# A change to a kernel

A Trainium2 kernel in raw Bass. Each change is traced through the code before it is run; then its result is given, and at the end why.

## The inputs

From the reference program:

~~~python
D_MODEL = 1024
BATCH = 1
SEQ = 512
DEPTH = 1
DEC_BATCH = 8
DEC_SEQ = 16
PAST_LEN = 512
CHUNK = 64
N_HEADS = 8
HEAD_DIM = 64
ATTN_WIDTH = N_HEADS * HEAD_DIM
CONV_WIDTH = 512
CONV_K = 3
Q_BLOCK = 128
N_GROUPS = 4
EXPERTS_PER_GROUP = 4
N_EXPERTS = N_GROUPS * EXPERTS_PER_GROUP
TOP_K = 2
D_EXPERT = 512
PLE_DIM = 256
EPS = 1e-6
IN_SIZES = (ATTN_WIDTH, ATTN_WIDTH, ATTN_WIDTH, CONV_WIDTH, CONV_WIDTH, CONV_WIDTH, D_MODEL, D_MODEL)
IN_TOTAL = sum(IN_SIZES)
kernel_name = "stickbreak_shortconv_hmoe_stream_step"
_drawn_inputs = setup_inputs
def setup_inputs(seed: int = 0) -> dict:
    key = jax.random.key(seed)
    ks = jax.random.split(key, 32)
    def nrm(k, shape, scale=1.0):
        return jax.random.normal(k, shape, jnp.float32) * scale
    L = DEPTH
    return {
        'x_prompt': nrm(ks[0], (BATCH, SEQ, D_MODEL)),
        'x_sample': nrm(ks[1], (DEC_BATCH, DEC_SEQ, D_MODEL)),
        'cache_k': nrm(ks[2], (L, DEC_BATCH, PAST_LEN, N_HEADS, HEAD_DIM)),
        'cache_v': nrm(ks[3], (L, DEC_BATCH, PAST_LEN, N_HEADS, HEAD_DIM)),
        'state_conv': nrm(ks[4], (L, DEC_BATCH, CONV_K - 1, CONV_WIDTH)),
        'p_prompt': nrm(ks[5], (L, BATCH, SEQ, PLE_DIM)),
        'p_sample': nrm(ks[6], (L, DEC_BATCH, DEC_SEQ, PLE_DIM)),
        'ln_mix': 1.0 + nrm(ks[7], (L, D_MODEL), 0.05),
        'w_in': nrm(ks[8], (L, D_MODEL, IN_TOTAL), D_MODEL ** -0.5),
        'q_norm': 1.0 + nrm(ks[9], (L, HEAD_DIM), 0.05),
        'k_norm': 1.0 + nrm(ks[10], (L, HEAD_DIM), 0.05),
        'conv_w': nrm(ks[11], (L, CONV_K, CONV_WIDTH), CONV_K ** -0.5),
        'w_attn_branch': nrm(ks[12], (L, ATTN_WIDTH, D_MODEL), ATTN_WIDTH ** -0.5),
        'w_conv_branch': nrm(ks[13], (L, CONV_WIDTH, D_MODEL), CONV_WIDTH ** -0.5),
        'w_out': nrm(ks[14], (L, D_MODEL, D_MODEL), D_MODEL ** -0.5),
        'ln_ffn': 1.0 + nrm(ks[15], (L, D_MODEL), 0.05),
        'w_router_group': nrm(ks[16], (L, D_MODEL, N_GROUPS), D_MODEL ** -0.5),
        'b_router_group': nrm(ks[17], (L, N_GROUPS), 0.01),
        'w_router_expert': nrm(ks[18], (L, D_MODEL, N_EXPERTS), D_MODEL ** -0.5),
        'b_router_expert': nrm(ks[19], (L, N_EXPERTS), 0.01),
        'w_exp_gate': nrm(ks[20], (L, N_EXPERTS, D_MODEL, D_EXPERT), D_MODEL ** -0.5),
        'w_exp_up': nrm(ks[21], (L, N_EXPERTS, D_MODEL, D_EXPERT), D_MODEL ** -0.5),
        'w_exp_down': nrm(ks[22], (L, N_EXPERTS, D_EXPERT, D_MODEL), D_EXPERT ** -0.5),
        'ln_ple': 1.0 + nrm(ks[23], (L, D_MODEL), 0.05),
        'w_ple_gate': nrm(ks[24], (L, D_MODEL, D_MODEL), D_MODEL ** -0.5),
        'w_ple_proj': nrm(ks[25], (L, PLE_DIM, D_MODEL), PLE_DIM ** -0.5),
    }
def setup_inputs(seed=0):
    import zlib
    import numpy as np
    out = dict(_drawn_inputs(seed))
    spreads = {}
    factors = {'q_norm': 4.24, 'b_router_group': 11.064, 'b_router_expert': 5.901, 'ln_ple': 7.294}
    for name, (base, spread) in spreads.items():
        noise = np.random.default_rng([zlib.crc32(name.encode()), seed]).standard_normal(out[name].shape)
        drawn = base * np.exp(spread * noise) if base else spread * noise
        out[name] = __import__('jax').numpy.asarray(drawn.astype(out[name].dtype))
    for name, factor in factors.items():
        out[name] = (out[name] * factor).astype(out[name].dtype)
    return out
~~~

## The kernel

This version passes the check below. Parts that the changes do not touch are left out, as marked.

~~~python
from contextlib import ExitStack
import numpy as np
import concourse.bass as bass
from concourse import mybir
F32, F32R, BF16, I32 = mybir.dt.float32, mybir.dt.float32r, mybir.dt.bfloat16, mybir.dt.int32
ACT, ALU, AX = mybir.ActivationFunctionType, mybir.AluOpType, mybir.AxisListType
P = 128
D = 1024
KD = D // P
TP, B, TS = 512, 8, 16
T = TP + B * TS
NT = T // P
# ... lines 13 to 19 left out
NE = NG * EG
# ... lines 21 to 32 left out
U_P, U_M = U_D + KD, U_D + KD + 2
# ... lines 34 to 36 left out
NSTREAM = 12
U_G = U_M + NE * NSTREAM
G_X, G_STATE, G_QK, G_CONV, G_PLE, G_R, G_F = 0, 10, 11, 21, 22, 27, 37
class Unit:
    def __init__(self, c, stride=0, k=0):
        self.c, self.stride, self.k, self.slot = c, stride, k, c % RING
        v = c - U_M
        self.deep = v >= RING or stride == NSTREAM
        if not self.deep:
            self.raw, self.turn = c % RING, c // RING + 1
            return
        self.raw, self.turn = v % NSTREAM, v // NSTREAM + 1
        if self.raw < RING:
            self.raw = (U_M + self.raw) % RING
            self.turn += len(range(self.raw, U_M, RING))
        elif v >= NE * NSTREAM:
            self.raw += 4
    def plus(self, n):
        return Unit(self.c + n, self.stride, self.k)
    def count(self, less=0):
        return (self.c + 1 - less) + self.stride * self.k
    def loaded(self):
        return 16 * self.turn + 16 * (self.stride // (NSTREAM if self.deep else RING)) * self.k
    def split_before(self):
        if not self.deep:
            return self.count(RING)
        return self.count(NSTREAM - 4 if self.c >= U_G + 4 else NSTREAM)
    def mm(self, less=0):
        return 5 * (self.c + 1 - less) + 5 * self.stride * self.k
    def half(self, h):
        return 5 * self.c + (2, 5)[h] + 5 * self.stride * self.k
def program(nc, I, O):
    ctx = ExitStack()
    with ctx:
# ... lines 71 to 98 left out
        before = sb("before", [P, P], BF16)
# ... lines 100 to 154 left out
        HT = Region(2 * KD * T * 4)
# ... lines 156 to 187 left out
        xe, xh, xl, si, hm, mh, ml, y = HT.lay(
            ("xe", [P, 2, D], F32), ("xh", [P, KD, P], F32R), ("xl", [P, KD, P], F32R), ("si", [P, FE], F32),
            ("hm", [P, FE], F32), ("mh", [P, FE // P, P], F32R), ("ml", [P, FE // P, P], F32R), ("y", [P, 2, D], F32))
# ... lines 191 to 216 left out
        s_hi = sem("weights_hi")
        s_lo = sem("weights_lo")
# ... lines 219 to 292 left out
        s_hm = sem("hidden")
# ... lines 294 to 325 left out
        def load_unit(sp, u, src):
            if u.c >= RING:
                sp.wait_ge(s_lo, u.split_before())
            sp.dma_start(raws[u.raw], src).then_inc(s_raw[u.raw], 16)
        def load_columns(sp, u, w, j):
            nk = w.shape[0] // P
            src = w.rearrange("(k p) (j c) -> p k j c", p=P, c=P)[:, :, bass.ds(j, 1)].rearrange("p k o c -> p k (o c)")
            sp.wait_ge(s_lo, u.split_before())
# ... lines 334 to 338 left out
        def split_hi(act, u, short=False):
            act.wait_ge(s_raw[u.raw], u.loaded())
            if u.c >= RING:
                act.wait_ge(s_mm, u.mm(RING))
            nc.scalar.activation(part(whi[:, u.slot], short), part(raws[u.raw], short), ACT.Copy).then_inc(s_hi, 1)
        def split_lo(dve, u, short=False):
            dve.wait_ge(s_hi, u.count())
            nc.vector.tensor_tensor(out=part(wlo[:, u.slot], short), in0=part(raws[u.raw], short),
                                    in1=part(whi[:, u.slot], short).bitcast(F32), op=ALU.subtract).then_inc(s_lo, 1)
        def gate_hi(act, i):
            u = Unit(U_G + i)
# ... lines 350 to 357 left out
        def gate_lo(dve, i):
            u = Unit(U_G + i)
            dve.wait_ge(s_hi, u.count())
# ... lines 361 to 364 left out
            ins.then_inc(s_lo, 1)
# ... lines 366 to 383 left out
        def halves(n):
            first = n + sum(1 for m in range(n) if m % 4 == 3 or m in (2, 6))
            after = 1 if n % 4 == 3 or n in (2, 6, 16) else 0
            return [first], [first + 1] * after
        def half_rows(h):
            return slice(h * HALF, (h + 1) * HALF)
        def three(pe, out, a_hi, a_lo, b_hi, b_lo, first, last):
            pe.matmul(out, a_hi, b_hi, start=first, stop=False, skip_group_check=True)
# ... lines 392 to 404 left out
        def _(sp):
# ... lines 406 to 421 left out
            def conv_block(c):
                load_columns(sp, gate_unit(c), w_in, 8 * KW + number(c))
                load_columns(sp, gate_unit(c).plus(1), flat("w_conv_branch"), number(c))
            def attn_block(c):
                load_columns(sp, gate_unit(c), w_in, 6 * KW - KD + number(c))
                load_columns(sp, gate_unit(c).plus(1), flat("w_attn_branch"), number(c) - KD)
# ... lines 428 to 470 left out
            sp.wait_ge(s_mm, gate_unit(B - 1).plus(1).mm())
# ... lines 472 to 479 left out
            for n in range(2):
                load_unit(sp, Unit(u), rows(flat("w_ple_proj"), 0, n * W))
                u += 1
            assert u == U_M
            gup = [I[n].rearrange("o e (p q) f -> p (o e) (q f)", p=P) for n in ("w_exp_gate", "w_exp_up")]
            dwn = I["w_exp_down"].rearrange("o e (p q) f -> p (o e) (q f)", p=P)
            def gate_up_src(e, j):
                return gup[j // 4][:, bass.ds(e, 1), 2 * W * (j % 4):2 * W * (j % 4 + 1)].rearrange("p o c -> p (o c)")
            def down_src(e, j):
                return dwn[:, bass.ds(e, 1), D * j:D * (j + 1)].rearrange("p o c -> p (o c)")
            def load_rows(u, src):
                sp.wait_ge(s_lo, u.split_before())
                sp.dma_start(raws[u.raw].rearrange("p a c -> p (a c)"), src).then_inc(s_raw[u.raw], 16)
            sp.wait_ge(s_hn, 2 * NT)
            for j in range(4):
                load_rows(Unit(U_M + j), gate_up_src(0, j))
            sp.wait_ge(s_rt, 1)
            for j in range(4, 8):
                load_rows(Unit(U_M + j), gate_up_src(0, j))
            sp.wait_ge(s_sq, 2 * NT)
            for j in range(2):
                load_rows(Unit(U_M + 8 + j), down_src(0, j))
            sp.wait_ge(s_mm, 5 * (U_P + 2))
            for j in range(2):
                load_rows(Unit(U_M + 10 + j), gate_up_src(1, j))
            sp.wait_ge(s_scat, 16 * 2 * NT)
            sp.dma_start(xe[:, 1], Xd[C:2 * C, :]).then_inc(s_xe[1], 16)
            sp.wait_ge(s_xt, 2)
            sp.dma_start(xe[:, 0], Xd[2 * C:3 * C, :]).then_inc(s_xe[0], 16)
            for j in range(2, 8):
                load_rows(Unit(U_M + 10 + j), gate_up_src(1, j))
            for j in range(2, 4):
                load_rows(Unit(U_M + 16 + j), down_src(0, j))
            for j in range(4):
                load_rows(Unit(U_M + 20 + j), gate_up_src(2, j))
            def expert_loads(e, par, rows_next=True):
                if rows_next:
                    sp.wait_ge(s_xt, 2 * e)
                    sp.dma_start(xe[:, 1 - par], Xd[bass.ds((e + 1) * C, C), :]).then_inc(s_xe[1 - par], 16)
                for j in range(4, 8):
                    load_rows(Unit(U_M - 4 + j, NSTREAM, e), gate_up_src(e, j))
                for j in range(4):
                    load_rows(Unit(U_M + 4 + j, NSTREAM, e), down_src(e - 1, j))
                if rows_next:
                    for j in range(4):
                        load_rows(Unit(U_M + 8 + j, NSTREAM, e), gate_up_src(e + 1, j))
            with sp.Fori(0, NE // 2 - 2) as i:
# ... lines 527 to 533 stand in the diff
                load_unit(sp, Unit(U_G + i), rows(flat("w_ple_gate"), 2 * i, 0))
            sp.wait_ge(s_flag, 1)
            over = sp.value_load(flag[0:1, 0:1], min_val=0, max_val=1)
            with sp.If(over > 0):
                sp.wait_ge(s_scatv, 16 * 2 * NT)
                sp.wait_ge(s_lo, Unit(U_G - 1).count())
                with sp.Fori(0, NE) as e:
                    with sp.Fori(0, OV_TILES) as o:
                        n = e * OV_TILES + o
                        sp.wait_ge(s_o_act, 3 * n + 3)
                        sp.dma_start(xe[:, 0], Xd[bass.ds(NE * C + n * P, P), :]).then_inc(s_o_x, 16)
                        for j in range(12):
                            if j >= RING:
                                sp.wait_ge(s_o_pe, 14 * n + j - 2)
                            sp.dma_start(raws[8 + j % RING].rearrange("p a c -> p (a c)"),
                                         gate_up_src(e, j) if j < 8 else down_src(e, j - 8)).then_inc(s_o_raw[j % RING], 16)
                sp.wait_ge(s_o_act, 3 * NE * OV_TILES + 3)
            for i in range(4, 8):
                load_unit(sp, Unit(U_G + i), rows(flat("w_ple_gate"), 2 * (i - 4), W))
            for i in range(2 * NT):
                n, t = i // NT, i % NT
                dst = (O[0].rearrange("o (t p) d -> p (o t) d", p=P)[:, t] if t < NT - 1
                       else O[1].rearrange("b s d -> (b s) d"))
                sp.wait_ge(s_eo, i + 1)
                sp.dma_start(dst[:, n * W:(n + 1) * W], eo[:, i % 4]).then_inc(s_out[i % 4], 16)
            for i in range(4):
                sp.wait_ge(s_out[i], 16 * len(range(i, 2 * NT, 4)))
            sp.wait_ge(s_ko[0], 16 * 2)
            sp.wait_ge(s_ko[1], 16 * 3)
            sp.wait_ge(s_vout, 16 * NT)
            sp.wait_ge(s_ncvo, 32)
        @block.gpsimd
        def _(pool):
            pl_ = nc.gpsimd
            for tile, value in ((ident, 0.0), (identb, 0.0), (diagmask, 0.0), (before, 1.0), (onesb, 1.0), (ones1, 1.0),
                                (mhalf, -0.5), (zero, 0.0), (spread, 0.0), (newmask, 0.0), (earlier, 1.0)):
                pl_.memset(tile[:], value).then_inc(s_made, 1)
            pl_.iota(eidx[:], pattern=[[1, NE]], base=0, channel_multiplier=0,
                     allow_small_or_imprecise_dtypes=True).then_inc(s_made, 1)
            pl_.iota(eidxc[:], pattern=[[C, NE]], base=0, channel_multiplier=0,
                     allow_small_or_imprecise_dtypes=True).then_inc(s_made, 1)
            pl_.iota(places[:], pattern=[[1, C]], base=0, channel_multiplier=0,
                     allow_small_or_imprecise_dtypes=True).then_inc(s_made, 1)
            pl_.iota(nowhere[:], pattern=[[P, 2], [2 * P, NT]], base=NOWHERE, channel_multiplier=1,
                     allow_small_or_imprecise_dtypes=True).then_inc(s_made, 1)
            pool.wait_ge(s_made, 15)
            pl_.affine_select(out=earlier[:], in_=earlier[:], compare_op=ALU.is_gt, fill=0.0, base=0,
# ... lines 581 to 647 left out
            pool.wait_ge(s_free, F_CC + 4 * KW)
            pl_.tensor_copy(cpk[:, :, 0:2], up[:, :, TP:TP + 2]).then_inc(s_cpk, 1)
            for j in range(KW):
                pl_.tensor_copy(cpk[:, j, 2:].rearrange("p (b s) -> p b s", s=2), us[:, j, :, TS:TS + 2]).then_inc(s_cpk, 1)
            pool.wait_ge(s_trf, G_CONV + 1)
            pool.dma_start(O[4].rearrange("o b j c -> (o b j) c"), ncv[0:2]).then_inc(s_ncvo, 16)
            pool.dma_start(O[7].rearrange("o b j c -> (o b j) c"), ncv[2:]).then_inc(s_ncvo, 16)
            pool.wait_ge(s_av, NSTEP)
            pool.wait_ge(s_vout, 16 * NT)
            pl_.memset(vn[:], 0.0)
            pl_.memset(an_t[:], 0.0)
            pl_.memset(beta[:, PAST + TS:], 0.0).then_inc(s_pad, 1)
            for t in range(NT):
                row_rms(NT + t)
            def scatter(slots, done):
                for t in range(NT):
                    for k in range(2):
                        pool.indirect_dma_start(out=Xd[:, :], out_offset=bass.IndirectOffsetOnAxis(
                            ap=slots[:, k, t:t + 1], axis=0), in_=h2[:, t, :], in_offset=None).then_inc(done, 16)
            pool.wait_ge(s_zero, 16 * NE)
            pool.wait_ge(s_slotm, 1)
            scatter(slotm, s_scat)
            pool.wait_ge(s_flag, 1)
            over = pool.value_load(flag[0:1, 0:1], min_val=0, max_val=1)
            pool.wait_ge(s_slot, 1)
            with pool.If(over > 0):
                with pool.Fori(0, NE * OV_TILES) as o:
                    pool.dma_start(Xd[bass.ds(NE * C + o * P, P), :].rearrange("r (a b) -> r a b", b=P),
                                   zero[:, None, :].to_broadcast([P, D // P, P])).then_inc(s_zero, 16)
                pool.wait_ge(s_zero, 16 * (NE + NE * OV_TILES))
                scatter(slotv, s_scatv)
                pool.wait_ge(s_scatv, 16 * 2 * NT)
            def store_y(e, par):
                pool.wait_ge(s_y, 2 * e + 2)
                pool.dma_start(Yd[bass.ds(e * C, C), :], y[:, par]).then_inc(s_yo[par], 16)
            with pool.Fori(0, NE // 2 - 1) as i:
                store_y(2 * i, 0)
                store_y(2 * i + 1, 1)
            store_y(NE - 2, 0)
            with pool.If(over > 0):
                pl_.tensor_tensor(free_[0:1], ones1[0:1], ones1[0:1], ALU.add).then_inc(s_o_free, 1)
                with pool.Fori(0, NE * OV_TILES) as o:
                    pool.wait_ge(s_o_act, 3 * o + 6)
                    pool.dma_start(Yd[bass.ds(NE * C + o * P, P), :], y[:, 0]).then_inc(s_o_st, 16)
                    pool.wait_ge(s_o_st, 16 * o + 16)
                    pl_.tensor_tensor(free_[0:1], ones1[0:1], ones1[0:1], ALU.add).then_inc(s_o_free, 1)
            pool.wait_ge(s_yo[0], 16 * NE // 2)
            pool.wait_ge(s_yo[1], 16 * (NE // 2 - 1))
            pool.wait_ge(s_yz, 16)
            pool.wait_ge(s_lo, Unit(U_G - 5).count())
            def gather(i, n_rows):
                if i >= NYG:
                    pool.wait_ge(s_yu, added(i - NYG))
                pool.indirect_dma_start(out=yg[:, i % NYG, :], out_offset=None, in_=Yd[0:n_rows, :],
                                        in_offset=bass.IndirectOffsetOnAxis(ap=slot[:, i % 2, i // 2:i // 2 + 1], axis=0)
                                        ).then_inc(s_yg[i % NYG], 16)
            def gather_all(n_rows):
                for i in range(2 * NT):
                    gather(i, n_rows)
                for t in range(NT):
                    row_rms(2 * NT + t)
            at_step = step[0]
            with pool.If(over > 0):
                gather_all(NE * C + NE * OV_TILES * P)
            step[0] = at_step
            with pool.Else():
                gather_all(NE * C)
        @block.scalar
        def _(act):
            sc = nc.scalar
            hi = lambda u: split_hi(act, Unit(u))
            def square(i, out, wait_sem, value):
                act.wait_ge(wait_sem, value)
                if i % NT:
                    act.wait_ge(s_sq, i)
                sc.activation(out[:, :], x[:, i % NT], ACT.Square, accum_out=ss[:, i:i + 1]).then_inc(s_sq, 1)
            def norm_hi(g, t, half):
                act.wait_ge(s_tr, g + 1)
                sc.activation(hh[:, 4 * half:4 * half + 4, t * P:(t + 1) * P],
                              ring_bank(g)[:, :].rearrange("p (k t) -> p k t", k=4), ACT.Copy).then_inc(s_trh, 1)
            def x_hi(t):
                for half in range(2):
                    norm_hi(G_X + 2 * t + half, t, half)
            def rows_out(c, t):
                n = c * NT + t
                act.wait_ge(s_mm, tile_done(4 * c, t, c < 2))
                if c < 2:
                    if n >= 2:
                        act.wait_ge(s_qn1, n - 1)
                    sc.activation(zb[:, n % 2], bank[t][:, :], ACT.Copy).then_inc(s_free, 1)
                else:
                    act.wait_ge(s_trf, G_STATE + 1)
                    sc.activation(v[:, t], bank[t][:, :], ACT.Copy).then_inc(s_free, 1)
            def x_square(t):
                square(t, junk, s_x[t], 16)
            x_square(0)
            hi(0)
            x_hi(0)
            hi(1)
# ... lines 747 to 775 left out
            def conv_scalar(k):
# ... lines 777 to 782 left out
                if h == 1 and c == 2:
                    split_hi(act, Unit(U_C + j), j % 2 == 1)
# ... lines 785 to 806 left out
            for n in range(NSTEP + 1):
# ... lines 808 to 814 left out
                first, after = halves(n)
                for k in first:
# ... lines 817 to 849 left out
            for b in range(B):
# ... lines 851 to 858 left out
                split_hi(act, gate_unit(b + 2))
                split_hi(act, gate_unit(b + 2).plus(1), True)
# ... lines 861 to 865 left out
            split_hi(act, gate_unit(10))
            split_hi(act, gate_unit(10).plus(1), True)
            def block_gates(c):
                gate(c, 0)
                gate(c, 1)
                split_hi(act, gate_unit(later(c, 2)))
                split_hi(act, gate_unit(later(c, 2)).plus(1), True)
# ... lines 873 to 922 left out
            def hidden_hi(e, mh=mh):
                act.wait_ge(s_ht, e + 1)
                sc.activation(mh[:, :, :], bank[6][:, :].rearrange("p (k t) -> p k t", k=4), ACT.Copy).then_inc(s_hth, 1)
            def out_rows(n, e, par, turn, unit):
                act.wait_ge(s_mm, unit.half(n))
                act.wait_ge(s_yo[par], 16 * turn)
                sc.activation(y[:, par, n * W:(n + 1) * W], bank[2 + n][:, :], ACT.Copy).then_inc(s_y, 1)
            rows_hi(0)
            for t in range(3, NT):
                ple_out(1, t)
            hi(U_P + 5)
            for j in range(4, 8):
                hi(U_M + j)
            silu(0, Unit(U_M + 3))
            for j in range(8, 11):
                hi(U_M + j)
            act.wait_ge(s_gt, 1)
            sc.activation(places_t[:, 0:4 * P], bank[2][:, :], ACT.Copy).then_inc(s_g, 1)
            sc.activation(places_t[:, 4 * P:], bank[3][:, 0:P], ACT.Copy).then_inc(s_g, 1)
            hidden_hi(0)
            hi(U_M + 11)
            hi(U_M + 12)
            rows_hi(1)
            hi(U_M + 13)
            def last_hi(n):
                act.wait_ge(s_mm, Unit(U_G - 1).half(n))
                sc.activation(yh[:, n], bank[n][:, :], ACT.Copy).then_inc(s_yh, 1)
            def expert_scalar(e, par, turn):
                u = lambda j: Unit(U_M - 4 + j, NSTREAM, e)
                for j in range(4, 8):
                    split_hi(act, u(j))
                hidden_hi(e - 1)
                silu(e, u(3))
                for j in range(8, 12):
                    split_hi(act, u(j))
                rows_hi(e + 1)
                split_hi(act, u(12))
                split_hi(act, u(13))
                out_rows(0, e - 1, 1 - par, turn, u(11))
                split_hi(act, u(14))
                split_hi(act, u(15))
                out_rows(1, e - 1, 1 - par, turn, u(11))
            for j in range(14, 18):
                hi(U_M + j)
            silu(1, Unit(U_M + 13))
            for j in range(18, 22):
                hi(U_M + j)
            rows_hi(2)
            hi(U_M + 22)
            hi(U_M + 23)
            out_rows(0, 0, 0, 0, Unit(U_M + 19))
            out_rows(1, 0, 0, 0, Unit(U_M + 19))
            expert_scalar(2, 0, 0)
            with act.Fori(1, NE // 2 - 1) as i:
# ... lines 977 to 993 stand in the diff
            last_hi(1)
            gate_hi(act, 3)
            act.wait_ge(s_flag, 1)
            over = act.value_load(flag[0:1, 0:1], min_val=0, max_val=1)
            with act.If(over > 0):
                act.wait_ge(s_yo[0], 16 * NE // 2)
                act.wait_ge(s_hm, NE)
                sc.activation(si[:, 0:1], ss[:, 0:1], ACT.Copy).then_inc(s_o_act, 3)
                act.wait_ge(s_o_act, 3)
                with act.Fori(0, NE * OV_TILES) as o:
                    act.wait_ge(s_o_pe, 14 * o + 5)
                    sc.activation(si[:, :], bank[0][:, :], ACT.Silu).then_inc(s_o_act, 1)
                    act.wait_ge(s_o_free, o + 1)
                    act.wait_ge(s_o_pe, 14 * o + 14)
                    for n in range(2):
                        sc.activation(y[:, 0, n * W:(n + 1) * W], bank[2 + n][:, :], ACT.Copy).then_inc(s_o_act, 1)
            def gates(n, t):
                i = n * NT + t
                act.wait_ge(s_mm, tile_done(U_G + 4 * n, t, n == 0))
                act.wait_ge(s_r, 2 * NT + t + 1)
                if i >= 4:
                    act.wait_ge(s_out[i % 4], 16 * (i // 4))
                sc.activation(eo[:, i % 4], bank[t][:, :], ACT.Sigmoid, scale=rr[:, 2 * NT + t:2 * NT + t + 1]
                              ).then_inc(s_free, 1)
            for t in range(NT):
                if t >= 2:
                    gates(0, t - 2)
                for half in range(2):
                    norm_hi(G_F + 2 * t + half, t, half)
                square(2 * NT + t, junk3, s_yu, 4 * t + 4)
            gates(0, NT - 2)
            for i in range(4, 7):
                gate_hi(act, i)
            gates(0, NT - 1)
            gate_hi(act, 7)
            for t in range(NT):
                gates(1, t)
        @block.vector
        def _(dve):
            ve = nc.vector
            lo = lambda u: split_lo(dve, Unit(u))
            step = [0]
            def link(ins):
                step[0] += 1
                ins.then_inc(s_vc, 1)
                dve.wait_ge(s_vc, step[0])
# ... lines 1040 to 1165 left out
            def conv_vector_rest(k):
# ... lines 1167 to 1175 left out
                else:
                    split_lo(dve, Unit(U_C + j), j % 2 == 1)
# ... lines 1178 to 1197 left out
            for n in range(NSTEP + 1):
# ... lines 1199 to 1202 left out
                first, after = halves(n)
                for k in first:
# ... lines 1205 to 1207 left out
                for k in first:
# ... lines 1209 to 1244 left out
            def gated(c, h, out):
                dve.wait_ge(s_gate, 2 * number(c) + 2)
                dve.wait_ge(s_mm, gate_unit(c).plus(1).half(h))
# ... lines 1248 to 1258 left out
            for b in range(B):
# ... lines 1260 to 1269 left out
                split_lo(dve, gate_unit(b + 2))
                if b:
                    kept(b - 1, (b - 1) % 2)
                split_lo(dve, gate_unit(b + 2).plus(1), True)
# ... lines 1274 to 1287 left out
            def merged_block(c):
                split_lo(dve, gate_unit(later(c, 2)))
                merged(c)
                split_lo(dve, gate_unit(later(c, 2)).plus(1), True)
# ... lines 1292 to 1415 left out
            ve.tensor_scalar(flag[0:1, 0:1], bank[7][0:1, 0:1], 1.0, None, ALU.min).then_inc(s_flag, 1)
            def rows_lo(e):
                for half in range(2):
                    dve.wait_ge(s_xh, 2 * e + half + 1)
                    tt(xl[:, 4 * half:4 * half + 4], bank[4 + half][:, :].rearrange("p (k t) -> p k t", k=4),
                       xh[:, 4 * half:4 * half + 4].bitcast(F32), ALU.subtract).then_inc(s_xl, 1)
            def hidden(e, last_up_unit):
                dve.wait_ge(s_mm, last_up_unit.mm())
                dve.wait_ge(s_si, e + 1)
                dve.wait_ge(s_ht, e)
                tt(hm[:, :], bank[1][:, :], si[:, :], ALU.mult).then_inc(s_hm, 1)
            def hidden_lo(e, mh=mh, ml=ml):
                dve.wait_ge(s_hth, e + 1)
                tt(ml[:, :, :], bank[6][:, :].rearrange("p (k t) -> p k t", k=4), mh[:, :, :].bitcast(F32),
                   ALU.subtract).then_inc(s_htl, 1)
            rows_lo(0)
            for j in range(3, 11):
                lo(U_M + j)
            hidden(0, Unit(U_M + 7))
            hidden_lo(0)
            lo(U_M + 11)
            lo(U_M + 12)
            rows_lo(1)
            lo(U_M + 13)
            def last_lo(n):
                dve.wait_ge(s_yh, n + 1)
                tt(yl[:, n], bank[n][:, :], yh[:, n].bitcast(F32), ALU.subtract).then_inc(s_yl, 1)
            def expert_vector(e):
                u = lambda j: Unit(U_M - 4 + j, NSTREAM, e)
                for j in range(4, 8):
                    split_lo(dve, u(j))
                hidden_lo(e - 1)
                for j in range(8, 11):
                    split_lo(dve, u(j))
                hidden(e, u(7))
                split_lo(dve, u(11))
                rows_lo(e + 1)
                for j in range(12, 16):
                    split_lo(dve, u(j))
            for j in range(14, 21):
                lo(U_M + j)
            hidden(1, Unit(U_M + 17))
            lo(U_M + 21)
            rows_lo(2)
            lo(U_M + 22)
            lo(U_M + 23)
# ... lines 1462 to 1478 stand in the diff
            last_lo(1)
            dve.wait_ge(s_flag, 1)
            over = dve.value_load(flag[0:1, 0:1], min_val=0, max_val=1)
            with dve.If(over > 0):
                ve.memset(gmax[:], 0.0).then_inc(s_o_dve, 3)
                with dve.Fori(0, NE * OV_TILES) as o:
                    dve.wait_ge(s_o_pe, 14 * o + 1)
                    for half in range(2):
                        ins = ve.tensor_copy(oxT[:, 4 * half:4 * half + 4],
                                             bank[4 + half][:, :].rearrange("p (k t) -> p k t", k=4))
                    ins.then_inc(s_o_dve, 1)
                    dve.wait_ge(s_o_pe, 14 * o + 9)
                    dve.wait_ge(s_o_act, 3 * o + 4)
                    tt(hm[:, :], bank[1][:, :], si[:, :], ALU.mult).then_inc(s_o_dve, 1)
                    dve.wait_ge(s_o_pe, 14 * o + 10)
                    ve.tensor_copy(omT[:, :, :], bank[6][:, :].rearrange("p (k t) -> p k t", k=4)).then_inc(s_o_dve, 1)
            def rows_added(t):
                for k in range(2):
                    i = 2 * t + k
                    dve.wait_ge(s_yg[i % NYG], 16 * (i // NYG + 1))
                    dve.wait_ge(s_yu, added(i) - 1)
                    ve.scalar_tensor_tensor(out=x[:, t], in0=yg[:, i % NYG], scalar=gate[:, k, t:t + 1], in1=x[:, t],
                                            op0=ALU.mult, op1=ALU.add).then_inc(s_yu, 1)
            def last_added(t):
                for n in range(2):
                    cols = slice(n * W, (n + 1) * W)
                    dve.wait_ge(s_dealt, 2 * t + n + 1)
                    dve.wait_ge(s_yu, 4 * t + 2)
                    ve.scalar_tensor_tensor(out=x[:, t, cols], in0=dealt_bank(t, n)[:, :], scalar=gate15[:, t:t + 1],
                                            in1=x[:, t, cols], op0=ALU.mult, op1=ALU.add).then_inc(s_yu, 1)
            def rows3_lo(t):
                for half in range(2):
                    norm_lo(G_F + 2 * t + half, t, half)
            def result(n, t):
                i = n * NT + t
                cols = slice(n * W, (n + 1) * W)
                dve.wait_ge(s_free, F_G + i + 1)
                link(tt(eo[:, i % 4], eo[:, i % 4], pp[:, t, cols], ALU.mult))
                tt(eo[:, i % 4], eo[:, i % 4], x[:, t, cols], ALU.add).then_inc(s_eo, 1)
            rows_added(0)
            last_added(0)
            gate_lo(dve, 3)
            for t in range(NT):
                if t + 1 < NT:
                    rows_added(t + 1)
                rows3_lo(t)
# ... lines 1525 to 1536 left out
        def _(pe):
# ... lines 1538 to 1545 left out
            def natural(u0, nu, free, a_hi, a_lo, before_unit=None, before_tile=None):
                for i in range(nu):
                    u = Unit(u0 + i)
                    pe.wait_ge(s_lo, u.count())
# ... lines 1550 to 1562 left out
            def tile_by_tile(u0, free, a_hi, a_lo, between):
                for t in range(NT):
                    for i in range(4):
                        between(t, i)
                        if t == 0:
                            pe.wait_ge(s_lo, u0 + i + 1)
# ... lines 1569 to 1579 left out
            def by_column(u, nk, b_hi, b_lo, h, out):
                pe.wait_ge(s_lo, u.count())
# ... lines 1582 to 1589 left out
            def branch_half(c, h, b_hi, b_lo):
                pe.wait_ge(s_gate, 2 * number(c) + h + 1)
                by_column(gate_unit(c).plus(1), KW, b_hi, b_lo, h, bank[5 + h])
# ... lines 1593 to 1610 left out
            def qk_rows(first, places):
                def before(a, b):
                    if (a, b) in places:
                        n = first + places.index((a, b))
# ... lines 1615 to 1659 left out
            for n in range(NSTEP + 1):
                if n < NSTEP:
                    scores(n)
                first, after = halves(n)
                for k in first:
# ... lines 1665 to 1795 left out
            natural(U_P, 1, F_P, ph, pl, before_tile=p_tile)
            def ple_tile(t):
                u = Unit(U_P + 1)
                if t == 0:
                    pe.wait_ge(s_lo, u.count())
                pe.wait_ge(s_free, F_P + (t + 1 if t < NT - 1 else NT))
                for k in range(2):
                    a = (slice(0, P), k, slice(t * P, (t + 1) * P))
                    ins = three(pe, ple_bank(1, t)[:, :], ph[a], pl[a], whi[:, u.slot, k], wlo[:, u.slot, k], k == 0, k == 1)
                ins.then_inc(s_mm, 1)
            ple_tile(0)
            ple_tile(1)
            pe.wait_ge(s_M, 1)
            for t in range(NT):
                out = bank[6][:, P + t * NE:P + (t + 1) * NE]
                ins = pe.matmul(out, before[:, :], Mb[:, t], start=True, stop=t == 0, skip_group_check=True)
                for s in range(t):
                    ins = pe.matmul(out, onesb[:, :], Mb[:, s], start=False, stop=s == t - 1, skip_group_check=True)
            ins.then_inc(s_rk, 1)
            ple_tile(2)
            pe.wait_ge(s_free, F_P + NT)
            pe.wait_ge(s_trf, G_F)
            for t in range(NT):
                pe.wait_ge(s_oh, t + 1)
                for k in range(KD):
                    ins = pe.matmul(bank[4 + k // 4][:, (k % 4) * P:(k % 4 + 1) * P], h2[:, t, k * P:(k + 1) * P],
                                    oh[:, t], start=t == 0 and k % 4 == 0, stop=t == NT - 1, skip_group_check=True)
                    if t == NT - 1 and k % 4 == 3:
                        ins.then_inc(s_xt, 1)
            pe.wait_ge(s_ovm, 1)
            pe.matmul(bank[7][0:1, 0:1], ovm[:, 0:1], ones1[:, 0:1], start=True, stop=True).then_inc(s_ov, 1)
            ple_tile(3)
            pe.wait_ge(s_flag, 1)
            ple_tile(4)
            def expert_rows(e, par, turn):
                pe.wait_ge(s_xe[par], 16 * turn + 16 * par)
                for half in range(2):
                    if not (isinstance(e, int) and e == 0):
                        pe.wait_ge(s_xl, 2 * e - 1 + half)
                    for q in range(4):
                        ins = pe.transpose(bank[4 + half][:, q * P:(q + 1) * P],
                                           xe[:, par, (4 * half + q) * P:(4 * half + q + 1) * P], ident[:, :])
                    ins.then_inc(s_xt, 1)
            def product(u, out, a_hi, a_lo, k0, first, last):
                pe.wait_ge(s_lo, u.count())
                for kk in range(2):
# ... lines 1842 to 1854 stand in the diff
                pe.wait_ge(s_htl, e)
# ... lines 1856 to 1868 stand in the diff
                              i == 0, i == 3).then_inc(s_mm, 2 + n)
            gate_or_up(Unit(U_M), 0, 0)
            gate_or_up(Unit(U_M + 4), 0, 1)
            pe.wait_ge(s_free, F_G)
            pe.wait_ge(s_oh15, 1)
            for t in range(NT):
                ins = pe.transpose(bank[2 + t // 4][:, (t % 4) * P:(t % 4 + 1) * P], oh15[:, t], ident[:, :])
            ins.then_inc(s_gt, 1)
            hidden_rows(0)
            pe.wait_ge(s_g, 2)
            def first_down(u, i):
                pe.wait_ge(s_htl, 1)
                pe.wait_ge(s_lo, u.count())
                for n in range(2):
                    three(pe, bank[2 + n][:, :], mh[:, i], ml[:, i], whi[:, u.slot, n], wlo[:, u.slot, n],
                          i == 0, i == 3).then_inc(s_mm, 2 + n)
            def expert(e, par, turn):
                u = Unit(U_M - 4, NSTREAM, e)
                gate_or_up(u, e, 0)
                hidden_rows(e - 1)
                gate_or_up(u.plus(4), e, 1)
                expert_rows(e + 1, 1 - par, turn)
                down(u.plus(8), e - 1)
            first_down(Unit(U_M + 8), 0)
            expert_rows(1, 1, 0)
            first_down(Unit(U_M + 9), 1)
            gate_or_up(Unit(U_M + 10), 1, 0)
            gate_or_up(Unit(U_M + 14), 1, 1)
            expert_rows(2, 0, 1)
            first_down(Unit(U_M + 18), 2)
            first_down(Unit(U_M + 19), 3)
            expert(2, 0, 1)
            with pe.Fori(1, NE // 2 - 1) as i:
# ... lines 1902 to 1911 stand in the diff
            with pe.If(over > 0):
                with pe.Fori(0, NE * OV_TILES) as o:
                    pe.wait_ge(s_o_dve, 3 * o + 3)
                    pe.wait_ge(s_o_act, 3 * o + 3)
                    pe.wait_ge(s_o_x, 16 * o + 16)
                    for k in range(KD):
                        ins = pe.transpose(bank[4 + k // 4][:, (k % 4) * P:(k % 4 + 1) * P], xe[:, 0, k * P:(k + 1) * P],
                                           ident[:, :])
                    ins.then_inc(s_o_pe, 1)
                    pe.wait_ge(s_o_dve, 3 * o + 4)
                    for j in range(12):
                        if j == 8:
                            pe.wait_ge(s_o_dve, 3 * o + 5)
                            for q in range(4):
                                ins = pe.transpose(bank[6][:, q * P:(q + 1) * P], hm[:, q::FE // P], ident[:, :])
                            ins.then_inc(s_o_pe, 1)
                            pe.wait_ge(s_o_dve, 3 * o + 6)
                        pe.wait_ge(s_o_raw[j % RING], 48 * o + 16 * (j // RING) + 16)
                        for kk in range(2):
                            if j < 8:
                                k = 2 * (j % 4) + kk
                                ins = pe.matmul(bank[j // 4][:, :], oxT[:, k], raws[8 + j % RING][:, kk], start=k == 0,
                                                stop=k == KD - 1)
                            else:
                                ins = pe.matmul(bank[2 + kk][:, :], omT[:, j - 8], raws[8 + j % RING][:, kk], start=j == 8,
                                                stop=j == 11, skip_group_check=True)
                        ins.then_inc(s_o_pe, 1)
                pe.wait_ge(s_o_act, 3 * NE * OV_TILES + 3)
            def rows3(t):
                pe.wait_ge(s_yu, 4 * t + 4)
                for half in range(2):
                    tr_rows(G_F + 2 * t + half, x[:, t, half * W:(half + 1) * W])
            def last_dealt(t):
                if t == 0:
                    pe.wait_ge(s_y, 2 * (NE - 1))
                if t >= 2:
                    pe.wait_ge(s_yu, 4 * t)
                if t == NT - 1:
                    pe.wait_ge(s_free, F_G + 1)
                a = places_t[:, t * P:(t + 1) * P]
                for n in range(2):
                    pe.wait_ge(s_yl, n + 1)
                    pe.matmul(dealt_bank(t, n)[:, :], a, yh[:, n], start=True, stop=False, skip_group_check=True)
                    pe.matmul(dealt_bank(t, n)[:, :], a, yl[:, n], start=False, stop=True, skip_group_check=True
                              ).then_inc(s_dealt, 1)
            def g_between(t, i):
# ... lines 1958 to 1967 left out
            tile_by_tile(U_G, F_G, hh, hl, g_between)
            natural(U_G + 4, 4, F_G + NT, hh, hl)
# ... lines 1970 to 1973 left out
    arrays, I = {}, {}
# ... lines 1975 to 1977 left out
        I[name] = nc.dram_tensor("in_" + name, a.shape, mybir.dt.from_np(a.dtype), kind="ExternalInput").ap()
# ... lines 1979 to 1984 left out
~~~

## The check

Each version is built for the chip and then run in the instruction-level simulator with its race detector on. The run must end, and the outputs must be finite and agree with the reference within bounds. A version can fail by a data race, a semaphore race, a deadlock, NaN or inf, wrong values, a read of memory that it has not written, or a refusal by the build. The simulator fills memory that was never written with NaN and refuses most reads of bytes that still belong to an earlier tile.

## Change 1, to the kernel above

~~~diff
--- before.py
+++ after.py
@@ -527,7 +527,10 @@
                 expert_loads(2 * i + 2, 0)
                 expert_loads(2 * i + 3, 1)
             expert_loads(NE - 2, 0)
-            expert_loads(NE - 1, 1, rows_next=False)
+            for j in range(4):
+                load_rows(Unit(U_G - 12 + j), down_src(NE - 2, j))
+            for j in range(4, 8):
+                load_rows(Unit(U_G - 12 + j), gate_up_src(NE - 1, j))
             for j in range(4):
                 load_rows(Unit(U_G - 4 + j), down_src(NE - 1, j))
             for i in range(4):
@@ -977,17 +980,19 @@
                 expert_scalar(2 * i + 1, 1, i)
                 expert_scalar(2 * i + 2, 0, i)
             u = lambda j: Unit(U_M - 4 + j, NSTREAM, NE - 1)
-            for j in range(4, 8):
+            for j in range(4, 6):
                 split_hi(act, u(j))
             hidden_hi(NE - 2)
+            split_hi(act, u(6))
+            split_hi(act, u(7))
             silu(NE - 1, u(3))
-            for j in range(8, 14):
+            for j in range(8, 11):
+                split_hi(act, u(j))
+            out_rows(0, NE - 2, 0, NE // 2 - 1, u(7))
+            out_rows(1, NE - 2, 0, NE // 2 - 1, u(7))
+            for j in range(11, 16):
                 split_hi(act, u(j))
             hidden_hi(NE - 1, mhz)
-            split_hi(act, u(14))
-            out_rows(0, NE - 2, 0, NE // 2 - 1, u(11))
-            out_rows(1, NE - 2, 0, NE // 2 - 1, u(11))
-            split_hi(act, u(15))
             for i in range(3):
                 gate_hi(act, i)
             last_hi(0)
@@ -1462,17 +1467,14 @@
             with dve.Fori(2, NE - 1) as e:
                 expert_vector(e)
             u = lambda j: Unit(U_M - 4 + j, NSTREAM, NE - 1)
-            for j in range(4, 8):
+            for j in range(4, 6):
                 split_lo(dve, u(j))
             hidden_lo(NE - 2)
-            for j in range(8, 11):
+            for j in range(6, 15):
                 split_lo(dve, u(j))
-            hidden(NE - 1, u(7))
-            for j in range(11, 14):
-                split_lo(dve, u(j))
+            hidden(NE - 1, u(11))
             hidden_lo(NE - 1, mhz, mlz)
-            for j in range(14, 16):
-                split_lo(dve, u(j))
+            split_lo(dve, u(15))
             for i in range(3):
                 gate_lo(dve, i)
             last_lo(0)
@@ -1842,13 +1844,15 @@
                     ins = three(pe, out, a_hi[:, k0 + kk], a_lo[:, k0 + kk], whi[:, u.slot, kk], wlo[:, u.slot, kk],
                                 first and kk == 0, last and kk == 1)
                 ins.then_inc(s_mm, 5)
-            def gate_or_up(u, e, which):
+            def gate_or_up(u, e, which, half_way=None):
                 if which == 0:
                     pe.wait_ge(s_xl, 2 * e + 2)
                     pe.wait_ge(s_si, e)
                 else:
                     pe.wait_ge(s_hm, e)
                 for i in range(4):
+                    if i == 2 and half_way:
+                        half_way()
                     product(u.plus(i), bank[which][:, :], xh, xl, 2 * i, i == 0, i == 3)
             def hidden_rows(e):
                 pe.wait_ge(s_hm, e + 1)
@@ -1856,13 +1860,11 @@
                 for q in range(4):
                     ins = pe.transpose(bank[6][:, q * P:(q + 1) * P], hm[:, q::FE // P], ident[:, :])
                 ins.then_inc(s_ht, 1)
-            def down(u, e, first=2, mh=mh, ml=ml, half_way=None):
+            def down(u, e, first=2, mh=mh, ml=ml):
                 pe.wait_ge(s_htl, e + 1)
                 if first:
                     pe.wait_ge(s_y, 2 * e)
                 for i in range(4):
-                    if i == 2 and half_way:
-                        half_way()
                     pe.wait_ge(s_lo, u.plus(i).count())
                     for n in range(2):
                         three(pe, bank[first + n][:, :], mh[:, i], ml[:, i], whi[:, u.plus(i).slot, n], wlo[:, u.plus(i).slot, n],
@@ -1902,10 +1904,10 @@
                 expert(2 * i + 1, 1, i + 1)
                 expert(2 * i + 2, 0, i + 1)
             u = Unit(U_M - 4, NSTREAM, NE - 1)
-            gate_or_up(u, NE - 1, 0)
-            hidden_rows(NE - 2)
-            gate_or_up(u.plus(4), NE - 1, 1)
-            down(u.plus(8), NE - 2, half_way=lambda: hidden_rows(NE - 1))
+            gate_or_up(u, NE - 1, 0, half_way=lambda: hidden_rows(NE - 2))
+            down(u.plus(4), NE - 2)
+            gate_or_up(u.plus(8), NE - 1, 1)
+            hidden_rows(NE - 1)
             down(Unit(U_G - 4), NE - 1, 0, mhz, mlz)
             pe.wait_ge(s_flag, 1)
             over = pe.value_load(flag[0:1, 0:1], min_val=0, max_val=1)
~~~

### Trace

1. Hunks in order.
 - SP: the last loads become down 14, then up 15, then down 15, in units U_G-12..U_G-1 (`raws`, `s_raw`, `s_lo`).
 - ACT: `hidden_hi(14)` moves between hi u(5) and hi u(6). `out_rows(·, 14)` moves before hi u(11) and waits on u(7) instead of u(11). `hidden_hi(15, mhz)` follows hi u(15). Touched: whi slots, mh, mhz, y[:,0], banks 2, 3, 6, `s_mm`, `s_y`.
 - DVE: `hidden_lo(14)` follows lo u(5); `hidden(15)` waits on u(11) and follows lo u(14); lo u(15) comes last.
 - PE: `gate_or_up` gains `half_way` and `down` loses it. The order becomes gate 15 with `hidden_rows(14)` inside, down 14, up 15, `hidden_rows(15)`, down 15.

2. Unit numbers. u(j) = U_M-4+j+12·15 = U_G-16+j. u(0..3) hold gate 15: `expert_loads(14)` loads them as U_M+8+j+168 = U_G-16+j. New SP loads: j=0..3 go to U_G-12+j = u(4..7) with `down_src(14, j)`; j=4..7 go to U_G-8.. = u(8..11) with `gate_up_src(15, 4..7)`; U_G-4+j = u(12..15) with down 15. PE reads `down(u.plus(4), 14)`, `gate_or_up(u.plus(8), 15, 1)`, `down(Unit(U_G - 4), 15)`. Contents match on both sides.

3. Do the unstrided units name the same raw buffer and turn as the strided ones? `Unit(U_G-12)` has v=180: deep, raw 0, turn 16. The strided u(4) has v=0, turn 1, k=15, so `loaded()` = 16+16·15 = 256 = 16·16. For u(11), v=187 gives raw 7, turn 16, against v=7, turn 1+15. For v%12 below RING both take the same remapping and the same addition to the turn. The overflow code shows RING is 4: unit j-RING completes at 14n+j-2. No count disagrees.

4. Raw reuse. `load_rows` waits `s_lo >= c+1-12`, the split of unit c-12, the last user of that raw buffer. DVE splits still run in unit order: 4, 5, then 6..14, then 15. A lo split waits for the hi split, so both readers are covered.

5. `s_mm` totals. Each product adds 5 and each down unit adds 2+3. PE visits u(0)..u(15) in ascending order, so `mm()` and `half()` stay exact. `u(7).half(0)` is 5c+2, the bank 2 result of down 14's last unit; `half(1)` is 5c+5, bank 3. Moving `out_rows` to u(7) matches the new place of that product.

6. Can the start of the tail stall? PE runs u(0), u(1), whose splits expert 14 made. It then calls `hidden_rows(14)`, needing `s_hm` 15, set by `hidden(14)` in `expert_vector(14)`, and `s_htl` 14, set by `hidden_lo(13)`. ACT's hi u(4), u(5) need only u(0), u(1) done. `hidden_hi(14)` needs `s_ht` 15, which PE gives before u(2). Hi u(6), u(7) need u(2), u(3), which PE can run because their lo splits exist. DVE does lo u(4), u(5), then `hidden_lo(14)` after `s_hth` 15. Every wait points to work already reachable.

7. Middle. PE `down(14)` wants `s_htl` 15 (given), `s_y` 28 (two copies for each of experts 0..13, the last inside `expert_scalar(14)`), and lo u(4..7). ACT runs `silu(15, u(3))`, hi u(8..10) on u(4..6), then `out_rows` on u(7). None of these needs up 15. The `s_yo[0]` target 16·7 covers the stores of experts 0, 2, ..., 12, so y[:,0] is free.

8. End. Hi u(11) waits u(7); hi u(12..15) wait u(8..11). DVE reaches lo u(14), since hi u(14) needs only u(10). `hidden(15)` then waits u(11), whose lo split came earlier in that run, plus `s_si` 16 and `s_ht` 15. It sets `s_hm` 16, PE transposes, ACT having finished hi u(15) does `hidden_hi(15)`, and DVE does `hidden_lo(15)` then lo u(15). PE's down 15 needs `s_htl` 16 first and lo u(15) only at its last unit. The chain closes without a cycle.

9. Overwrites of mh and ml. `hidden_hi(14)` follows `s_ht` 15, raised by PE after down 13's matmuls; the Trainium skill's TensorE page states that matmuls start and complete in program order. ml is written after `s_hth`. mhz and mlz are written only after `s_ht` 16, when gate, up and down 14 are all finished, so even a layout over xh or mh would be safe against PE.

10. hm and si. `hidden(15)` waits `s_ht` 15, so transposes of hm for 14 are done. `silu(15)` overwrites si after ACT has observed `s_ht` 15, itself behind `s_hm` 15, so `hidden(14)` has read si. The body of `silu` is left out; this order does not depend on it.

11. PSUM banks. The skill's PSUM page makes two engines on one bank and quadrant an error. `silu(15)` reads bank 0 while PE is in banks 2 and 3. `out_rows(0)` reads bank 2 after its last write, with PE on bank 3 or bank 1. Up 15 writes bank 1 after `s_hm` 15. Down 15 takes banks 0 and 1 behind `s_htl` 16, which follows both readers. Bank 6 for 15 waits `s_htl` 15. The bank 6 transposes inside gate 15's open group touch another bank, so bank 0's written-bits stay.

12. xh and xl now live longer: up 15 reads them after down 14. Who could overwrite them? No `rows_hi(16)` exists. The pool is less obvious: `store_y(14)` now finishes earlier, so `s_yo[0]` 128 no longer implies up 15 is over, and neither does `s_lo >= Unit(U_G - 5).count()`, now met before `hidden(15)`. Does yg overlay xh? Its layout is left out. But that wait names the last use of raws 4..7 (v=184..187), and units U_G+4.. get `self.raw += 4`, skipping exactly raws 4..7. A raw is 4 KiB per partition, one yg row. This strongly suggests yg lies there. For that place the wait still suffices: lo u(11) means raw 7 has been read by both engines.

13. What gathers read in Yd: expert 14's rows wait on `s_yo[0]` 128 and the odd experts 1..13 on `s_yo[1]` 112. Expert 15 goes by `last_dealt`, whose first wait is `s_y` 30, after both copies of 14 out of banks 2 and 3.

14. Followers. `gate_hi(0..2)` come after `hidden_hi(15)`, and `gate_lo` after lo u(15), so slot order holds. `last_hi` waits on U_G-1. The overflow branch waits on `Unit(U_G - 1).count()` and `s_hm` 16, both still final. `hidden_rows` is looked up when the lambda runs, after its definition; no remaining `down` call passes `half_way`.

15. Weighing. Contents, counts, banks and wait chains agree. The riskiest access is the earlier gather into yg beside up 15's reads of xh and xl; `pool.wait_ge(s_lo, Unit(U_G - 5).count())` closes it if yg lies in raws 4..7, as the unit numbering indicates. A data race there is the remaining doubt. The forecast is a pass.

Verdict before the run: it passes the check (chance of passing: 86 in 100).

### Result

The version passed the check. It also gave the right result on a Trainium2 chip.

## Why change 1 passed

A near version failed with a data race:

~~~text
RaceCondition: Single-core race (core 0)
WRITE(yg_178) without proper synchronization with prior op READ(raw6_172) which is DVE instruction #704, but this WRITE is only synchronized with DVE instructions through #701. The current op is SDMA packets on SWDGE queue 0 (qPoolDynamic) engines 0,1,2,3,4,5,6,7,8,9,10,11,12,13,14,15 (#64 on engine 0).
Prior Instruction I-3887 : DVE TensorTensor wait:S[weights_hi]>=253 out=[dt.float32r@wlo_112_set:[[4096, 128], [1, 1024]]] in=[dt.float32@raw6_172_set:[[1024, 128], [1, 1024]], dt.float32@whi_111_set:[[4096, 128], [1, 1024]]] op=AluOpType.subtract  update:S[weights_lo]++1
[cut]
~~~

From that version to this one:

~~~diff
--- before.py
+++ after.py
@@ -698,5 +698,5 @@
             pool.wait_ge(s_yo[1], 16 * (NE // 2 - 1))
             pool.wait_ge(s_yz, 16)
-            pool.wait_ge(s_lo, Unit(U_G - 9).count())
+            pool.wait_ge(s_lo, Unit(U_G - 5).count())
             def gather(i, n_rows):
                 if i >= NYG:
~~~

The weak place is the Pool gather into `yg`. Change 1 lets `out_rows(0, NE - 2, ...)` wait on `u(7)` instead of `u(11)`, so `pool.wait_ge(s_yo[0], 16 * NE // 2)` no longer implies that `u(8)` to `u(11)` have been split. The line that still orders the gather is `pool.wait_ge(s_lo, Unit(U_G - 5).count())`.

The near version waits for `Unit(U_G - 9).count()`. Its message shows a `yg` write over `raw6`, with DVE ordered only through #701 while #704 reads `raw6`. That reader waits for `weights_hi` 253, so its unit is c = 252. `raw6` belongs to v = 186, which is `Unit(U_G - 6)`, or u(10), so U_G = 258. The near wait is then 250, met by u(7). The splits of u(7), u(8), u(9) and u(10) are consecutive on DVE, which fits #701 to #704.

The passing wait is 254, met by u(11), the last unit in raws 4 to 7. DVE adds to `s_lo` in unit order, and each low split waits for its high split, so both readers are finished. The rule comes from the code and the message: a DMA may overwrite an overlaid buffer that a compute engine reads only once its issuing engine is synchronized with the last reader, here by a wait on that reader's increment. In the kernel before change 1, 250 would probably have been covered by the `u(11)` wait in `out_rows` (not run).

The trace in hindsight. The forecast was right. Step 12 decided it: it saw that `s_yo[0]` 128 lost its old cover and that the `s_lo` wait carries the ordering.

Step 3 is false in "v=180: deep, raw 0, turn 16" and in "256 = 16·16". The remapping applies: U_G = 258 gives U_M = 66, so raw = 66 % 4 = 2, and the turn is 16 + 16 = 32. `loaded()` is 512, and the strided form gives 16·17 + 16·15 = 512. The two forms still agree.

Step 12 guessed the place of `yg` from the unit numbering, since the layout is left out. The message confirms the overlap with `raw6`; the run without a race settles the rest for the simulator. Step 10 left the body of `silu` unseen.

To carry over. When a reorder lets an earlier result release a store, recheck each DMA into overlaid memory that relied on that store's semaphore, and match its remaining wait to the last unit that reads those bytes.
